# A change to a kernel

A Trainium2 kernel in raw Bass. Each change is traced through the code before it is run; then its result is given, and at the end why.

## The inputs

From the reference program:

~~~python
D_MODEL = 1024
BATCH = 1
SEQ = 512
DEPTH = 1
SB_HEADS = 8
SB_HEAD_DIM = 64
SB_WIDTH = SB_HEADS * SB_HEAD_DIM
SB_BLOCK = 128
GLA_HEADS = 4
GLA_DK = 64
GLA_DV = 128
GLA_KW = GLA_HEADS * GLA_DK
GLA_VW = GLA_HEADS * GLA_DV
GLA_RANK = 16
GLA_TAU = 16.0
GLA_CHUNK = 64
D_FF = 2816
CONV_WIDTH = 3
EPS = 1e-6
IN_SIZES = (SB_WIDTH, SB_WIDTH, SB_WIDTH,
            GLA_KW, GLA_KW, GLA_VW, GLA_VW,
            GLA_RANK,
            D_MODEL, D_MODEL)
IN_TOTAL = sum(IN_SIZES)
DEPTH_2 = 2
N_MIXERS = 2
N_A_LAYERS = (DEPTH_2 + 1) // 2
N_B_LAYERS = DEPTH_2 // 2
CHUNK = 128
GATE_WIDTH = D_MODEL
GATE_GROUPS = 8
GATE_GROUP_DIM = GATE_WIDTH // GATE_GROUPS
WINDOW_DILATIONS = ((128, 1), (512, 4), (2048, 16))
N_DIL_GROUPS = len(WINDOW_DILATIONS)
ATT_HEADS = 8
HEAD_DIM = 64
ATT_WIDTH = ATT_HEADS * HEAD_DIM
N_BUCKETS = 32
MAX_EXACT = N_BUCKETS // 2
REL_MAX_DISTANCE = max(w for w, _ in WINDOW_DILATIONS)
D_FF_2 = 4 * D_MODEL
NEG_INF = -1e30
def setup_inputs(seed=0):
    out = dict(first_inputs(seed))
    for name, value in second_inputs(seed + 1).items():
        if name != "x":
            out[name + "_2"] = value
    return out
def setup_inputs(seed=0):
    import zlib
    import numpy as np
    out = dict(_drawn_inputs(seed))
    spreads = {}
    factors = {'b_gate': 8.0,
     'b_alpha': 2.968,
     'gla_norm_g': 6.777,
     'norm_ffn_g': 3.176,
     'conv_b': 8.0,
     'a_ln_g_2': 2.889,
     'a_ln_b_2': 7.053}
    for name, (base, spread) in spreads.items():
        noise = np.random.default_rng([zlib.crc32(name.encode()), seed]).standard_normal(out[name].shape)
        drawn = base * np.exp(spread * noise) if base else spread * noise
        out[name] = __import__('jax').numpy.asarray(drawn.astype(out[name].dtype))
    for name, factor in factors.items():
        out[name] = (out[name] * factor).astype(out[name].dtype)
    return out
~~~

## The kernel

This version passes the check below. Parts that the changes do not touch are left out, as marked.

~~~python
import math
from contextlib import ExitStack
import numpy as np
import concourse.bass as bass
from concourse import mybir
F32 = mybir.dt.float32
F32R = mybir.dt.float32r
ALU = mybir.AluOpType
ACT = mybir.ActivationFunctionType
AX = mybir.AxisListType.X
P = 128
T = 512
D = 1024
KD = D // P
EPS = 1e-6
NT = T // P
# ... lines 17 to 25 left out
TAU = 16.0
NEG = -1e30
OFF_Q, OFF_K, OFF_V = 0, 512, 1024
OFF_GQ, OFF_GK, OFF_GV, OFF_GR, OFF_GA = 1536, 1792, 2048, 2560, 3072
OFF_G0 = 3088
OFF_G1 = OFF_G0 + D
GLA_PLAN = [("decay", 0), ("q", 0), ("cumulate", 0), ("k", 0), ("va", 0), ("scale", 0), ("vb", 0), ("gate", 0),
            ("turn", 0), ("gate", 1), ("states", 0), ("gate", 2), ("q", 1), ("outputs", 0), ("decay", 1), ("k", 1),
            ("norms", 0), ("cumulate", 1), ("normed", 0), ("va", 1), ("scale", 1), ("normed", 1), ("vb", 1), ("gate", 3),
            ("turn", 1), ("gate", 4), ("states", 1), ("gate", 5), ("gate", 6), ("outputs", 1), ("gate", 7), ("norms", 1)]
GLA_UNITS = [e for e in GLA_PLAN if e[0] in ("q", "k", "va", "vb", "gate")]
N_GLA, N_SB = len(GLA_UNITS), 24
SB_R, SB_G, SB_Q, SB_V, SB_PAIR = 3, 4, 6, 8, 6
STREAM = [("ga", 1), ("gla", N_GLA), ("sb", N_SB), ("branch", 8), ("wout", 8), ("ffin", 2 * KF), ("ffout", 3 * KD),
# ... lines 40 to 43 left out
U0 = {}
NU = 0
for _name, _n in STREAM:
    U0[_name] = NU
    NU += _n
A0 = {}
NA = 0
for _name, _n in [("ga", 1), ("gla", N_GLA), ("sb", N_SB), ("branch", 16), ("wout", 8), ("ffin", 2 * KF), ("ffout", 8),
                  ("cgu", 8), ("cgout", 8), ("up00", 16), ("down00", 8), ("up01", 16), ("down01", 8),
                  ("dil", 36), ("dilout", 16), ("up10", 16), ("down10", 8), ("up11", 16), ("down11", 8)]:
    A0[_name] = NA
# ... lines 55 to 77 left out
TICKS, LAG_T, LAG_V = 4, 2, 4
STEPS = 64
STEP_AT = {}
for _p in range(4):
# ... lines 82 to 93 stand in the diff
    return base if i is None else i * step + base
class Chain:
    def __init__(self, eng, sem):
        self.eng, self.sem, self.n, self.i, self.step = eng, sem, 0, None, 0
# ... lines 98 to 107 left out
def build(nc, wst, xT, prm, cst, wup, wsT, bs, lngb, rb, onehot, fdram, out, upto=None):
    es = ExitStack()
    with es:
        def sb(name, shape, dt=F32, st=es):
            return st.enter_context(nc.sbuf_tensor(name, shape, dt))
        def sem(name):
            return es.enter_context(nc.semaphore(name))
# ... lines 115 to 129 left out
        rtok = sb("rtok", [P, NT])
# ... lines 131 to 133 left out
        with ExitStack() as m1:
            o_gla = sb("o_gla", [P, 4, T], F32, m1)
            gate_a = sb("gate_a", [P, KD, T], F32, m1)
            with ExitStack() as m:
                ga = sb("ga", [16, T], F32, m)
                wu = sb("wu", [16, 2 * P], F32, m)
                smask = sb("smask", [P, T], F32, m)
# ... lines 141 to 150 left out
            with ExitStack() as m:
                sqk = sb("sqk", [P, 4, T], F32R, m)
                svf = sb("svf", [P, T], F32, m)
                svp = sb("svp", [P, 2, 2, NT, P], F32R, m)
# ... lines 155 to 167 left out
        with ExitStack() as m:
# ... lines 169 to 171 left out
            lgb = sb("lgb", [P, 2, D], F32, m)
            vt = sb("vt", [P, NT, D], F32, m)
            vr = sb("vr", [P, 2, NT, D], F32R, m)
# ... lines 175 to 178 left out
            st6 = sb("st6", [P, NT, 2, 6], F32, m)
            mv = sb("mv", [P, NT, 4], F32, m)
            rtm = lgb[:, :, 0:T]
# ... lines 182 to 185 left out
        with ExitStack() as m:
            oA = sb("oA", [P, NT, 4, ROW], F32, m)
            oB = sb("oB", [P, NT, 4, ROW], F32, m)
            oP = sb("oP", [P, NT, 4, ROW], F32, m)
# ... lines 190 to 194 left out
            cAB = sb("cAB", [P, 4, NT, 4, 2], F32, m)
            sb("behind_mlp", [P, 36 * T - 3 * NT * 4 * ROW - 23 * T - NT * 32], F32, m)
# ... lines 197 to 202 left out
        def gate(f):
# ... lines 204 to 208 left out
        def weigh(eng, p):
            return [eng.tensor_tensor(o, o, cAB[:, k, :, p, :].unsqueeze(3).to_broadcast([P, NT, 2, DH]), ALU.mult)
                    for k, o in ((k, tile[:, :, p, 0:DEN].rearrange("p t (x d) -> p t x d", d=DH)) for k, tile in ((1, oA), (2, oP)))]
        def hl(tile, k):
            return tile[:, 0, k, :], tile[:, 1, k, :]
        s_raw = [sem("raw0_loaded"), sem("raw1_loaded")]
        s_hi = sem("unit_hi_done")
        s_split = sem("unit_split_done")
        s_unit = sem("unit_multiplied")
        s_par = sem("params_loaded")
        s_h0 = sem("h_loaded")
        s_con = sem("constants_made")
        s_free = sem("acc_bank_free")
        s_xhi = sem("x_hi_done")
        s_x = sem("x_split_done")
        s_sqd = sem("square_done")
        s_ss = sem("square_summed")
# ... lines 226 to 228 left out
        s_r = sem("operand_split_done")
# ... lines 230 to 232 left out
        s_gat = sem("gla_scores_copied")
        s_gdm = sem("decay_multiplied")
        s_gdc = sem("decay_vector_done")
# ... lines 236 to 241 stand in the diff
        s_gac = sem("gla_scalar_done")
        s_gpo = sem("gla_masked")
        s_sqk = sem("sb_qk_split")
# ... lines 245 to 255 left out
        s_cld = sem("chunk_gating_params_loaded")
# ... lines 257 to 311 left out
        def _(pe):
# ... lines 313 to 319 left out
            def x_tile(k):
                return xhi[:, k, :], xlo[:, k, :]
            def dense(u, a, groups, xs, i=None, us=0, as_=0, tick=None, banks=(0, 1)):
                flat = [(g, t) for g, ts in enumerate(groups) for t in ts]
                for n, (g, (j, t, k)) in enumerate(flat):
                    if n == 0 or flat[n - 1][1][0] != j:
                        unit_ready(u + j, i, us)
                    first = n == 0 or flat[n - 1][0] != g
                    end = n + 1 == len(flat) or flat[n + 1][0] != g
                    if first:
                        acc_wait(a + g - (len(banks) - 2), i, as_)
                    ins = mm3(pe, bank(banks[(a + g) % len(banks)]), w_tile((u + j) % SLOTS, t), xs(k), first, end)
                    if n + 1 == len(flat) or flat[n + 1][1][0] != j:
                        ins.then_inc(s_unit, 1)
                    if tick and n % 2:
                        tick(n // 2)
            def full(n_units):
                return [[(j, k, k) for k in range(UT)] for j in range(n_units)]
            def fresh(xs, made, count):
                def tile(k):
                    pe.wait_ge(made, count + k + 1)
                    return xs(k)
                return tile
            def loop(name, turns, nu, groups, xs, made, count, before=None):
                u, a, g = U0[name], A0[name], len(groups)
                assert nu % SLOTS == 0 and g % 2 == 0
                dense(u, a, groups[:1], fresh(xs, made, count))
                if before:
                    norm(before)
                dense(u, a + 1, groups[1:], xs)
                with pe.Fori(1, turns, 1) as i:
                    dense(u, a, groups, xs, i, nu, g)
            def norm(name):
                pe.wait_ge(s_ss, S0[name] + KD)
                pe.matmul(bank(7), ones, ssum[:, :], start=True, stop=True).then_inc(s_nmm, 1)
            pe.wait_ge(s_con, 2)
            pe.wait_ge(s_par, 64)
            norm("start")
            pe.wait_ge(s_x, KD)
            dense(U0["ga"], A0["ga"], full(1), x_tile)
            def decay(p):
                pe.wait_ge(s_gdv, 5 if p else 1)
                pe.matmul(bank(7), wu[:, p * P:(p + 1) * P], ga[:, :], start=True, stop=True).then_inc(s_gdm, 1)
            def turn(p):
                pe.wait_ge(s_free, A0["gla"] + GLA_UNITS.index(("vb", p)) + 1)
                pe.wait_ge(s_gdc, 3 * p + 3)
# ... lines 366 to 368 left out
                for n, src in enumerate((gt[:, 7, :], gf[:, 2, :], gf[:, 3, :])):
                    for t in range(NT):
                        ins = pe.transpose(bank(2 + n)[:, t * P:(t + 1) * P], src[:, t * P:(t + 1) * P], ident)
                    ins.then_inc(s_gpe, 1)
                for x in range(2):
                    r = slice(64 * x, 64 * x + 64)
                    for t in range(NT):
# ... lines 376 to 389 left out
            def outputs(p):
                pe.wait_ge(s_gdv, 1 + 8 * p + 6)
                for x in range(2):
                    r = slice(64 * x, 64 * x + 64)
                    for t in range(NT):
# ... lines 395 to 406 left out
            for what, p in GLA_PLAN:
                if (what, p) in GLA_UNITS:
                    n = GLA_UNITS.index((what, p))
                    dense(U0["gla"] + n, A0["gla"] + n, full(1), x_tile)
                elif what == "decay":
                    decay(p)
# ... lines 413 to 420 left out
            def branch(n, count):
                if n == 1:
                    pe.wait_ge(s_free, A0["branch"])
                    pe.wait_ge(s_sac, 19)
                    pe.wait_ge(s_r, R0["osb"])
                for j in range(n - 1, n - 1 + count):
                    dense(U0["branch"] + j, A0["branch"] + 2 * j, [[(0, 4 * m + k, k) for k in range(4)] for m in range(2)],
                          (lambda k: ogla_pair(k)) if j < 4 else x_tile, banks=BRANCH_BANKS)
            pe.wait_ge(s_gdv, 17)
            pe.wait_ge(s_gac, 4)
            for p in range(4):
                u, a = U0["sb"] + SB_PAIR * p, A0["sb"] + SB_PAIR * p
                V, A = 8 * p, 5 * p
                def units(j, n=1):
                    dense(u + j, a + j, full(n), x_tile)
# ... lines 436 to 487 left out
            pe.wait_ge(s_r, R0["y"])
# ... lines 489 to 498 left out
            for f in range(2):
                for j in range(4):
                    u = U0["cgv"] + 4 * f + j
                    unit_ready(u)
                    for kk in range(2):
                        k = 2 * j + kk
                        if f == 0:
                            pe.wait_ge(s_x, X0["final1"] + k + 1)
# ... lines 507 to 524 left out
            pe.wait_ge(s_r, R0["ug"])
# ... lines 526 to 542 left out
            def mlp(layer, before):
                m_t = lambda k: hl(mh, k)
                for half in range(2):
                    loop(f"up{layer}{half}", 4, 4, full(4), x_tile, s_x, X0[before], None if half else before)
# ... lines 547 to 549 left out
                    loop(f"down{layer}{half}", 2, 8, groups, m_t, s_r, R0[f"up{layer}{half}"])
# ... lines 551 to 598 left out
            def outputs_turned(j, b):
                for t in range(NT):
                    ins = pe.transpose(bank(b)[:, t * P:(t + 1) * P], oA[:, t, j, 0:DEN], ident)
                ins.then_inc(s_otr, 1)
            def attend(k, q):
                if k and k % 3 == 0 and q == 1:
                    v = k // 3 - 1
                    pe.wait_ge(s_free, A0["dil"] + k)
                    if v:
                        pe.wait_ge(s_dvs, v)
                    for t in range(NT):
                        src = dvf[:, t * P:(t + 1) * P] if v % 3 == 0 else dvf[:, t::4]
                        ins = pe.transpose(bank(7)[:, t * P:(t + 1) * P], src, ident)
                    ins.then_inc(s_dtv, 1)
                n = STEP_AT.get(TICKS * k + q)
                if n is None:
# ... lines 615 to 621 stand in the diff
                if OUT_AT <= n < OUT_AT + KD:
                    m = n - OUT_AT
                    pe.wait_ge(s_r, R0["dilo"] + 3)
                    for k in range(3):
# ... lines 626 to 628 left out
                        if k == 0:
                            acc_wait(A0["dilout"] + m)
                        ins = mm3(pe, bank((A0["dilout"] + m) % 2), w_tile(u % SLOTS, f), out_pair(k), k == 0, k == 2)
# ... lines 632 to 634 left out
                        ins.then_inc(s_dop, 1)
                if n == TRANSPOSE_AT:
                    pe.wait_ge(s_pmr, 3)
# ... lines 638 to 644 stand in the diff
                xs = x_tile if k else fresh(x_tile, s_x, X0["down01"])
                dense(U0["dil"] + k, A0["dil"] + k, full(1), xs, tick=lambda q: attend(k, q))
                if k == 0:
                    norm("down01")
            for tick in range(TICKS * 36, LAST_TICK):
                attend(tick // TICKS, tick % TICKS)
            pe.wait_ge(s_mrg, 1)
            outputs_turned(3, 2)
            pe.wait_ge(s_r, R0["up10"])
            u = U0["dilout"] + 3
            unit_ready(u)
            for m in range(KD):
                acc_wait(A0["dilout"] + KD + m)
                ins = mm3(pe, bank((A0["dilout"] + m) % 2), w_tile(u % SLOTS, m), out_pair(3), True, True)
# ... lines 659 to 664 left out
        def _(act):
# ... lines 666 to 674 left out
            def x_hi(m, xn, g, sn, i=None, s=0, mi=None):
                hm = h[:, m, :]
                if sn >= 2:
                    act.wait_ge(s_ss, at(sn - 1, i, s))
                if g is not None:
                    act.activation(xhi[:, m, :], hm, ACT.Copy, scale=par[:, 8 * g + m:8 * g + m + 1] if mi is None else
                                   par[:, bass.ds(mi + 8 * g, 1)]).then_inc(s_xhi, 1)
                elif i is not None:
                    act.wait_ge(s_h0, 16 * KD)
                act.activation(sq[:, sn % 2, :], hm, ACT.Square).then_inc(s_sqd, 1)
            def rms(name):
                act.wait_ge(s_nmm, N0[name] + 1)
                act.activation(rtmp[:, :], bank(7), ACT.Sqrt, bias=eps[:, 0:1], scale=1.0 / D).then_inc(s_nsq, 1)
            def residual(name, turns, nu, ng, g, first=0):
                u, a, sn = U0[name], A0[name], S0[first]
# ... lines 690 to 694 left out
                        act.wait_ge(s_free, at(a + m + 1, i, ng))
                        x_hi(i * ng + m, None, g, sn + m, i, ng, i * ng + m)
                rms(first)
            act.dma_start(par[:, :], prm).then_inc(s_par, 16)
            act.dma_start(con[:, :, :], cst[:, 0:4 * P].rearrange("p (a b) -> p a b", a=4)).then_inc(s_par, 16)
            for m in range(KD):
                act.dma_start(h[:, m, :], xT[m]).then_inc(s_h0, 16)
            act.dma_start(wu[:, :], wup).then_inc(s_par, 16)
            act.dma_start(smask[:, :], cst[:, 4 * P:4 * P + T]).then_inc(s_par, 16)
            act.wait_ge(s_par, 64)
            act.wait_ge(s_h0, 16 * KD)
            act.wait_ge(s_con, 2)
            for m in range(KD):
                x_hi(m, None, G_MIX, m)
                if m < LOOK:
                    hi(m - LOOK)
            rms("start")
            hi(0)
            for what, p in GLA_PLAN:
                if (what, p) in GLA_UNITS:
                    hi(U0["gla"] + GLA_UNITS.index((what, p)))
                elif what == "decay":
# ... lines 717 to 721 left out
                    chain(act.activation(gt[:, 1, :], gt[:, 1, :], ACT.Exp, scale=-1.0))
                    act.activation(gt[:, 1, :], gt[:, 1, :], ACT.Ln, bias=1.0).then_inc(s_gad, 1)
                elif what == "cumulate":
# ... lines 725 to 727 left out
                    act.activation(gt[:, 4, :], gt[:, 2, :], ACT.Exp, scale=1 / TAU)
                    act.activation(gt[:, 5, :], gt[:, 2, :], ACT.Exp, scale=-1 / TAU)
                    act.activation(gt[:, 6, :], gt[:, 3, :], ACT.Exp, scale=1 / TAU).then_inc(s_gad, 1)
                elif what == "norms":
                    for x in range(2):
                        act.wait_ge(s_gpe, 11 * p + 10 + x)
                        act.activation(gatt[:, x, :], bank(2 + x), ACT.Sqrt, bias=eps[:, 0:1], scale=1.0 / VG).then_inc(s_gac, 1)
            for j in range(3):
                hi(U0["sb"] + j)
            for p in range(4):
                u = U0["sb"] + SB_PAIR * p
                V, E = 8 * p, 6 * p
                def softplus(x):
# ... lines 741 to 745 left out
                    chain(act.activation(sl[:, :], sl[:, :], ACT.Exp, scale=-1.0))
# ... lines 747 to 754 left out
                act.wait_ge(s_free, A0["sb"] + SB_PAIR * p + SB_R + 1)
# ... lines 756 to 766 left out
            act.wait_ge(s_free, A0["branch"])
            for j in range(KD):
                if j:
                    hi(U0["branch"] + j)
                for m in range(2):
                    f = 2 * j + m
                    g, b = (gate(KD + f), 1) if j < 4 else (gate(f - KD), 0)
# ... lines 774 to 785 left out
            if run["cg"]:
                act.dma_start(wsf[:, :, :], wsT).then_inc(s_cld, 16)
                act.dma_start(bsb[:, :, :], bs.partition_broadcast(P)).then_inc(s_cld, 16)
                act.dma_start(lgb[:, :, :], lngb.partition_broadcast(P)).then_inc(s_cld, 16)
# ... lines 790 to 797 left out
            for f in range(2):
# ... lines 799 to 804 left out
                for t in range(NT):
                    act.activation(vt[:, t, f * T:(f + 1) * T], bank(CG_BANKS[f][t]), ACT.Gelu, scale=rtok[:, t:t + 1]).then_inc(s_cac, 1)
            act.wait_ge(s_cdv, 3)
            for t in range(NT):
                act.activation(mv[:, t, 2:3], mv[:, t, 1:2], ACT.Sqrt, bias=eps[:, 0:1]).then_inc(s_cac, 1)
            for m in range(KD):
                hi(U0["cgu"] + m)
                act.wait_ge(s_free, A0["cgu"] + m + 1)
                act.activation(uf[:, m, :], uf[:, m, :], ACT.Gelu).then_inc(s_cac, 1)
            residual("cgout", 2, 4, 4, G_MLP2, "cgout")
            def mlp(layer, g):
                for half in range(2):
                    up, dn = f"up{layer}{half}", f"down{layer}{half}"
                    k0 = 32 * layer + 16 * half
                    with act.Fori(0, 4, 1) as i:
                        for m in range(4):
                            hi(U0[up] + m, i, 4)
                            act.wait_ge(s_free, at(A0[up] + m + 1, i, 4))
# ... lines 823 to 837 left out
                    else:
                        for m in range(KD):
                            hi(U0[dn] + 2 * m)
                            hi(U0[dn] + 2 * m + 1)
                            act.wait_ge(s_free, A0[dn] + m + 1)
# ... lines 843 to 851 left out
            def permute(p0, p1):
                act.wait_ge(s_dof, 4 * p1)
                for t in range(NT):
                    act.dma_start(oP[:, t, p0:p1, :], oB[96 - 32 * t:P - 32 * t, :, p0:p1, :]).then_inc(s_perm, 16)
# ... lines 856 to 860 left out
            def attend(k, q):
                n = STEP_AT.get(TICKS * k + q)
                if n is None:
                    return
                if LAG_T <= n < STEPS + LAG_T:
# ... lines 866 to 871 left out
                if n < STEPS:
# ... lines 873 to 877 left out
                        act.wait_ge(s_dtr, n - 3)
                    act.activation(dp[:, n % 4, c0:], dl[:, n % 4, c0:], ACT.Exp, bias=o[:, tt, p, NMAX + x:NMAX + x + 1],
# ... lines 880 to 885 stand in the diff
                    factors(0, 0, 3)
            for k in range(36):
                hi(U0["dil"] + k)
                for q in range(TICKS):
# ... lines 890 to 896 stand in the diff
                    hi(U0["dilout"] + 3)
                act.wait_ge(s_free, A0["dilout"] + KD + m + 1)
# ... lines 899 to 904 left out
        def _(dve):
            chain = Chain(dve, s_dch)
            def lo(u, i=None, s=0):
# ... lines 908 to 911 left out
                dve.tensor_tensor(wlo[:, n % SLOTS, :], raw[:, n % 2, :], whi[:, n % SLOTS, :].bitcast(F32),
                                  ALU.subtract).then_inc(s_split, 1)
            def x_lo(m, xn, g, i=None, s=0, mi=None):
                dve.wait_ge(s_xhi, at(xn + 1, i, s))
                gain = par[:, 8 * g + m:8 * g + m + 1] if mi is None else par[:, bass.ds(mi + 8 * g, 1)]
                dve.scalar_tensor_tensor(xlo[:, m, :], h[:, m, :], gain, xhi[:, m, :].bitcast(F32), ALU.mult,
                                         ALU.subtract).then_inc(s_x, 1)
# ... lines 919 to 922 left out
            def split(hi_, lo_, src, sem_=None):
                chain(dve.tensor_copy(hi_, src))
                ins = dve.tensor_tensor(lo_, src, hi_.bitcast(F32), ALU.subtract)
                if sem_ is None:
                    chain(ins)
                else:
                    ins.then_inc(sem_, 1)
            def residual(name, turns, nu, ng, g):
                u, a = U0[name], A0[name]
                step = nu // ng
                with dve.Fori(0, turns, 1) as i:
                    for m in range(ng):
# ... lines 935 to 938 left out
                        dve.tensor_tensor(hm, hm, bank((a + m) % 2), ALU.add).then_inc(s_free, 1)
                        if g is not None:
                            x_lo(i * ng + m, X0[name] + m, g, i, ng, i * ng + m)
            def rows(u, a, dst, mul=rbc, op0=None, i=None, us=0):
                dve.wait_ge(s_unit, at(u + 1, i, us))
                dve.tensor_tensor(dst, bank(a % 2), mul[:, :], ALU.mult).then_inc(s_free, 1)
            dve.wait_ge(s_par, 64)
            dve.tensor_copy(trir[:, :, :], con[:, 1:3, :]).then_inc(s_con, 1)
            dve.wait_ge(s_h0, 16 * KD)
            for m in range(KD):
                x_lo(m, m, G_MIX)
                if m < LOOK:
                    lo(m - LOOK)
            inverse_rms("start")
            lo(0)
            rows(U0["ga"], A0["ga"], gt[:, 0, :])
            dve.wait_ge(s_free, 1)
            dve.tensor_copy(ga[:, :], gt[0:16, 0, :]).then_inc(s_gdv, 1)
            def normed(f):
# ... lines 958 to 960 left out
                dve.scalar_tensor_tensor(o, o, par[:, C_GG + f:C_GG + f + 1], gatt[:, f % 2, :], ALU.mult, ALU.mult).then_inc(s_gdn, 1)
            for what, p in GLA_PLAN:
                E = 11 * p
                if (what, p) in GLA_UNITS:
                    n = GLA_UNITS.index((what, p))
                    lo(U0["gla"] + n)
                    rows(U0["gla"] + n, A0["gla"] + n, gate(p) if what == "gate" else gf[:, ("q", "k", "va", "vb").index(what), :])
                elif what == "cumulate":
                    ba = par[:, C_BA + p:C_BA + p + 1]
                    dve.wait_ge(s_gad, 2 * p + 1)
                    chain(dve.tensor_scalar(gt[:, 0, :], bank(7), ba, 0.0, ALU.add, ALU.min))
                    chain(dve.tensor_tensor(gt[:, 0, :], gt[:, 0, :], gt[:, 1, :], ALU.subtract))
                    cum = gt[:, 2, :]
                    dve.tensor_tensor_scan(cum, smask[:, :], gt[:, 0, :], 0.0, ALU.mult, ALU.add).then_inc(s_gdc, 1)
# ... lines 975 to 977 left out
                    dve.tensor_tensor(gt[:, 3, :].rearrange("p (n c) -> p n c", c=GCH), lastc, c3, ALU.subtract).then_inc(s_gdc, 1)
                elif what == "scale":
                    dve.wait_ge(s_gad, 2 * p + 2)
                    dve.wait_ge(s_free, A0["gla"] + GLA_UNITS.index(("k", p)) + 1)
                    chain(dve.scalar_tensor_tensor(gt[:, 0, :], gf[:, 0, :], DH ** -0.5, gt[:, 4, :], ALU.mult, ALU.mult))
                    split(gqk[:, 0, :], gqk[:, 1, :], gt[:, 0, :])
                    chain(dve.tensor_tensor(gt[:, 1, :], gf[:, 1, :], gt[:, 5, :], ALU.mult))
                    split(gqk[:, 2, :], gqk[:, 3, :], gt[:, 1, :])
                    dve.tensor_tensor(gt[:, 7, :], gf[:, 1, :], gt[:, 6, :], ALU.mult).then_inc(s_gdc, 1)
                elif what == "turn":
                    for n in range(3):
                        dve.wait_ge(s_gpe, E + 1 + n)
                        split(gtok[:, 2 * n, :], gtok[:, 2 * n + 1, :], bank(2 + n), s_gdv)
# ... lines 991 to 993 left out
                elif what == "states":
                    for x in range(2):
                        r = slice(64 * x, 64 * x + 64)
                        dve.wait_ge(s_gpe, E + 6 + x)
                        for n in range(1, 8):
# ... lines 999 to 1001 left out
                            else:
                                chain(dve.scalar_tensor_tensor(gst[r, n, :], gst[r, n - 1, :], gt[r, 4, n * GCH - 1:n * GCH], ds,
                                                               ALU.mult, ALU.add))
                    split(gstr[:, 0, 1:8, :], gstr[:, 1, 1:8, :], gst[:, 1:8, :], s_gdv)
                    for x in range(2):
                        dve.wait_ge(s_gpo, 2 * p + x + 1)
                        split(gatr[:, 2 * x, :], gatr[:, 2 * x + 1, :], gatt[:, x, :], s_gdv)
                elif what == "outputs":
                    for x in range(2):
# ... lines 1011 to 1013 left out
                        dve.tensor_tensor(gatt[:, x, :], o, o, ALU.mult).then_inc(s_gdv, 1)
                elif what == "normed":
                    normed(p)
            def qk(u, a, p):
                for j in range(2):
# ... lines 1019 to 1023 left out
                    dve.scalar_tensor_tensor(dst, bank((a + j) % 2), DH ** -0.5 if j == 0 else 1.0, rbc[:, :], ALU.mult,
                                             ALU.mult).then_inc(s_free, 1)
                    dve.wait_ge(s_free, a + j + 1)
                    split(sqk[:, 2 * j, :], sqk[:, 2 * j + 1, :], dst, s_sqk)
            qk(U0["sb"], A0["sb"], 0)
            lo(U0["sb"] + 2)
            rows(U0["sb"] + 2, A0["sb"] + 2, svf[:, :])
            for p in range(4):
                u, a = U0["sb"] + SB_PAIR * p, A0["sb"] + SB_PAIR * p
# ... lines 1033 to 1040 left out
                for x in range(2):
                    d = slice(64 * x, 64 * x + 64)
                    chain(dve.tensor_copy(svp[:, 0, x, :, d], vv[:, :, d]))
                    ins = dve.tensor_tensor(svp[:, 1, x, :, d], vv[:, :, d], svp[:, 0, x, :, d].bitcast(F32), ALU.subtract)
# ... lines 1045 to 1048 left out
                def softplus(x):
                    dve.wait_ge(s_sac, A + 1 + x)
                    dve.scalar_tensor_tensor(ssp[:, x, :], bank(2 + 3 * x, 3)[:, 0:CW], 0.0, sl[:, :], ALU.max,
                                             ALU.add).then_inc(s_sdv, 1)
# ... lines 1053 to 1090 left out
            for j in range(KD):
# ... lines 1092 to 1095 left out
                for m in range(2):
# ... lines 1097 to 1099 left out
                    dve.tensor_tensor(g, g, bank(BRANCH_BANKS[a % 4]), ALU.mult).then_inc(s_free, 1)
# ... lines 1101 to 1106 left out
                if j == 1:
                    output()
                    dve.wait_ge(s_sdv, 32)
                    for k in range(4):
                        split(xhi[:, k, :], xlo[:, k, :], o_sb[:, k, :], s_r)
# ... lines 1112 to 1118 left out
            with dve.Fori(0, KF // 2, 1) as i:
                chain.loop(i, 2 * 4)
                for m in range(2):
                    u, a = U0["ffin"] + 2 * m, A0["ffin"] + 2 * m
# ... lines 1123 to 1127 left out
                    chain(dve.tensor_scalar(t, apad[:, 2:], tap(2), tap(3), ALU.mult, ALU.add))
                    chain(dve.scalar_tensor_tensor(t, apad[:, 1:T + 1], tap(1), t, ALU.mult, ALU.add))
                    dve.scalar_tensor_tensor(t, apad[:, 0:T], tap(0), t, ALU.mult, ALU.add).then_inc(s_cv, 1)
# ... lines 1131 to 1134 left out
                    chain(dve.tensor_tensor(gl[:, m, :], gl[:, m, :], gs[:, :], ALU.mult))
                    k = i * 2 + m
                    split(hid[:, 0, k, :], hid[:, 1, k, :], gl[:, m, :], s_r)
# ... lines 1138 to 1141 left out
            for m in range(KD):
                dve.scalar_tensor_tensor(h[:, m, :], h[:, m, :], par[:, 8 * G_FIN + m:8 * G_FIN + m + 1], rbc[:, :],
                                         ALU.mult, ALU.mult).then_inc(s_cv, 1)
# ... lines 1145 to 1158 left out
            for t in range(NT):
# ... lines 1160 to 1162 left out
            split(wsr[:, 0, :, :], wsr[:, 1, :, :], wsf[:, :, :], s_cdv)
            dve.wait_ge(s_cld, 48)
            for f in range(2):
# ... lines 1166 to 1168 left out
                for t in range(NT):
                    dve.wait_ge(s_cac, NT * f + t + 1)
                    chain(dve.bn_stats(st6[:, t, f, :], vt[:, t, f * T:(f + 1) * T]))
            for t in range(NT):
                ins = dve.bn_aggr(mv[:, t, 0:2], st6[:, t, :, :].rearrange("p a b -> p (a b)"))
                if t < NT - 1:
                    chain(ins)
                else:
                    ins.then_inc(s_cdv, 1)
            def layer_norm(t):
# ... lines 1179 to 1193 stand in the diff
                b4 = bank(2 + g % 4).rearrange("p (t c) -> p t c", c=P)
                m4 = rtm[:, g % 2, :].rearrange("p (t c) -> p t c", c=P)
                row = bsb[:, g:g + 1, :].to_broadcast([P, NT, P])
                dve.tensor_tensor(m4, b4, row, ALU.add).then_inc(s_cdv, 1)
                dve.wait_ge(s_cdv, 4 + g)
                chain(dve.tensor_tensor(rtm[:, g % 2, :], uf[:, g, :], rtm[:, g % 2, :], ALU.mult))
                split(ugh[:, g, :], ugl[:, g, :], rtm[:, g % 2, :], s_r)
            residual("cgout", 2, 4, 4, G_MLP2)
            inverse_rms("cgout")
            def mlp(layer, g):
                for half in range(2):
                    up, dn = f"up{layer}{half}", f"down{layer}{half}"
                    k0 = 32 * layer + 16 * half
                    with dve.Fori(0, 4, 1) as i:
                        chain.loop(i, 4)
                        for m in range(4):
                            lo(U0[up] + m, i, 4)
                            dve.wait_ge(s_unit, at(U0[up] + m + 1, i, 4))
                            dve.scalar_tensor_tensor(mr[:, m % 2, :], bank((A0[up] + m) % 2), 0.0, rbc[:, :], ALU.max,
                                                     ALU.mult).then_inc(s_free, 1)
                            dve.wait_ge(s_ms, at(k0 + m + 1, i, 4))
                            k = i * 4 + m
                            split(mh[:, 0, k, :], mh[:, 1, k, :], ms[:, m % 2, :], s_r)
# ... lines 1217 to 1224 left out
                    else:
                        for m in range(KD):
# ... lines 1227 to 1230 left out
                            dve.tensor_tensor(hm, hm, bank((A0[dn] + m) % 2), ALU.add).then_inc(s_free, 1)
# ... lines 1232 to 1244 left out
            def out_of_bank(k):
                p, g, j = k // 9, k // 3 % 3, k % 3
                u, a = U0["dil"] + k, A0["dil"] + k
# ... lines 1248 to 1253 left out
                dve.scalar_tensor_tensor(back, bank(a % 2), DH ** -0.5 if j == 0 else 1.0, rbc[:, :], ALU.mult,
                                         ALU.mult).then_inc(s_free, 1)
# ... lines 1256 to 1258 left out
                split(dqk[:, g, 2 * j, :], dqk[:, g, 2 * j + 1, :], dst, s_dqk)
            def merge(x, p0, p1):
# ... lines 1261 to 1267 left out
                chain(dve.tensor_tensor(c(1), c(0), nA, ALU.subtract))
                dve.tensor_tensor(c(2), c(0), nB, ALU.subtract).then_inc(s_min, 1)
                dve.wait_ge(s_mex, x + 1)
                chain(dve.tensor_tensor(dA, dA, c(1), ALU.mult))
                chain(dve.tensor_tensor(dB, dB, c(2), ALU.mult))
                chain(dve.tensor_tensor(dA, dA, dB, ALU.add))
                chain(dve.reciprocal(c(3), dA))
                chain(dve.tensor_tensor(c(1), c(1), c(3), ALU.mult))
                ins = dve.tensor_tensor(c(2), c(2), c(3), ALU.mult)
# ... lines 1277 to 1282 left out
                ins = dve.tensor_tensor(oA[:, :, p0, 0:DEN], oA[:, :, p0, 0:DEN], oP[:, :, p0, 0:DEN], ALU.add)
                ins.then_inc(s_mrg, 1)
            def add_part(m, part):
# ... lines 1286 to 1289 left out
                if part and m == 0:
                    dve.wait_ge(s_free, A0["dilout"] + KD)
                dve.tensor_tensor(h[:, m, :], h[:, m, :], bank((A0["dilout"] + m) % 2), ALU.add).then_inc(s_free, 1)
            def outputs_split(j, b):
                dve.wait_ge(s_otr, j + 1)
                b3 = bank(b).rearrange("p (t q) -> p t q", q=P)[:, :, ::-1]
# ... lines 1296 to 1302 stand in the diff
                        dve.wait_ge(s_dpv, 16 * (v // 3) - (0 if v % 3 else 8))
                    split(dvt[:, v % 3, 0, :], dvt[:, v % 3, 1, :], bank(7), s_dvs)
                n = STEP_AT.get(TICKS * k + q)
                if n is None:
                    return
                if n < STEPS:
# ... lines 1309 to 1315 left out
                    chain(dve.tensor_tensor(dl[:, n % 4, c0:], bank(2 + n % 2)[:, c0:256], bias[:, 2 * p + x, b0 + c0:b0 + 256], ALU.add))
                    dve.tensor_reduce(o[:, tt, p, NMAX + x:NMAX + x + 1], dl[:, n % 4, c0:], AX, ALU.max, negate=True).then_inc(s_dlg, 1)
                if LAG_T <= n < STEPS + LAG_T:
                    m = n - LAG_T
                    c0 = 0 if m % 4 or m // 8 % 2 else 128
# ... lines 1321 to 1327 stand in the diff
                    o3 = bank(6)[:, 0:256].rearrange("p (t d) -> p t d", d=DH)
                    o = oB[:, ::-1] if part else oA
                    dve.tensor_copy(o[:, :, p, x * DH:(x + 1) * DH], o3).then_inc(s_dof, 1)
                if n in OUT_UNITS:
                    lo(U0["dilout"] + OUT_UNITS.index(n))
                if OUT_AT < n <= OUT_AT + KD:
                    add_part(n - OUT_AT - 1, 0)
                if n == MERGE_AT:
                    merge(0, 0, 3)
                if n in SPLIT_AT:
                    j = SPLIT_AT.index(n)
                    outputs_split(j, (0, 1, 7)[j])
            dve.wait_ge(s_bld, 64)
            for k in range(37):
                for q in range(TICKS):
# ... lines 1343 to 1347 left out
            for tick in range(TICKS * 37, LAST_TICK):
                attend(tick // TICKS, tick % TICKS)
# ... lines 1350 to 1363 left out
            for m in range(KD):
                dve.scalar_tensor_tensor(h[:, m, :], h[:, m, :], par[:, 8 * G_FIN2 + m:8 * G_FIN2 + m + 1], rbc[:, :],
                                         ALU.mult, ALU.mult).then_inc(s_fin, 1)
        @block.gpsimd
        def _(pool):
            chain = Chain(pool, s_pch)
            def sum_squares(name):
                for m in range(KD):
# ... lines 1372 to 1375 left out
                    else:
                        pool.wait_ge(s_ss, n)
                        ins = pool.tensor_tensor(ssum[:, :], ssum[:, :], sq[:, n % 2, :], ALU.add)
# ... lines 1379 to 1381 left out
            for p in range(2):
                for x in range(2):
                    pool.wait_ge(s_gat, 2 * p + x + 1)
                    a3 = gatt[:, x, :].rearrange("p (t c) -> p t c", c=P)
                    chain(pool.affine_select(out=a3, in_=a3, pattern=[[0, NT], [1, P]], compare_op=ALU.is_ge, fill=0.0,
# ... lines 1387 to 1390 left out
            for p in range(4):
                for n in range(4):
# ... lines 1393 to 1397 left out
                    for c in range(NT):
# ... lines 1399 to 1402 left out
            for f in range(KD):
                pool.wait_ge(s_free, A0["branch"] + KD + f + 1)
                if f >= 2:
                    pool.wait_ge(s_r, R0["y"] + f - 1)
                pool.tensor_tensor(yf[:, f % 2, :], gate(f), gate(KD + f), ALU.add).then_inc(s_yad, 1)
# ... lines 1408 to 1411 left out
            if run["cg"]:
                pool.wait_ge(s_cld, 48)
# ... lines 1414 to 1419 stand in the diff
            if not run["mlp0"]:
                return
# ... lines 1422 to 1425 left out
            for p in range(3):
# ... lines 1427 to 1429 left out
                pool.tensor_tensor(o, o, oP[:, :, p, 0:DEN], ALU.add).then_inc(s_pmr, 1)
# ... lines 1431 to 1464 left out
def stream(a):
    w = a["w_in"][0]
    out = [units(w[:, OFF_GA:OFF_GA + P])]
    first = {"q": lambda p: OFF_GQ + P * p, "k": lambda p: OFF_GK + P * p, "va": lambda p: OFF_GV + 2 * P * p,
             "vb": lambda p: OFF_GV + 2 * P * p + P, "gate": lambda f: OFF_G0 + P * f}
# ... lines 1470 to 1527 left out
~~~

## The check

Each version is built for the chip and then run in the instruction-level simulator with its race detector on. The run must end, and the outputs must be finite and agree with the reference within bounds. A version can fail by a data race, a semaphore race, a deadlock, NaN or inf, wrong values, a read of memory that it has not written, or a refusal by the build. The simulator fills memory that was never written with NaN and refuses most reads of bytes that still belong to an earlier tile.

## Change 1, to the kernel above

~~~diff
--- before.py
+++ after.py
@@ -82,12 +82,12 @@
     for _s in range(8):
         STEP_AT[TICKS * (9 * _p + 3) + 3 * _s] = 16 * _p + _s
         STEP_AT[TICKS * (9 * _p + 9) + (3 * _s // 2 if _p < 3 else _s)] = 16 * _p + 8 + _s
-for _s in range(LAG_V):
-    STEP_AT[TICKS * 36 + 8 + _s] = STEPS + _s
-LAST_TICK = TICKS * 36 + 8 + LAG_V
 PERMUTE_AT, MERGE_AT = 52, 53
-TRANSPOSE_AT, SPLIT_AT, OUT_AT = 56, (56, 57, 58), 59
-OUT_UNITS = (57, 63, 66)
+TRANSPOSE_AT, SPLIT_AT, OUT_AT = 56, (57, 57, 58), 62
+for _s in range(STEPS, OUT_AT + KD + 1):
+    STEP_AT[TICKS * 36 + 8 + _s - STEPS] = _s
+LAST_TICK = TICKS * 36 + 8 + OUT_AT + KD + 1 - STEPS
+OUT_UNITS = (58, OUT_AT + 4, OUT_AT + 7)
 def step_of(n):
     return n // 16, n // 8 % 2, n // 4 % 2, n % 4
 def at(base, i=None, step=0):
@@ -236,6 +236,8 @@
         s_gad = sem("decay_scalar_done")
         s_gdn = sem("gla_outputs_normed")
         s_yad = sem("branches_added")
+        s_lnd = sem("v_normalized")
+        s_lng = sem("v_gain_applied")
         s_svz = sem("sb_values_zeroed")
         s_gpe = sem("gla_multiplied")
         s_gdv = sem("gla_vector_done")
@@ -615,7 +617,7 @@
                     return
                 if LAG_T <= n < STEPS + LAG_T:
                     turned(n - LAG_T)
-                if n >= LAG_V:
+                if LAG_V <= n < STEPS + LAG_V:
                     sums(n - LAG_V)
                 if n < STEPS:
                     logits(n)
@@ -638,7 +640,7 @@
                     pe.wait_ge(s_free, A0["dil"] + 36)
                     for j in range(2):
                         outputs_turned(j, j)
-                if n == TRANSPOSE_AT + 1:
+                if n == TRANSPOSE_AT + 2:
                     pe.wait_ge(s_dvs, 12)
                     outputs_turned(2, 7)
             for k in range(36):
@@ -880,6 +882,8 @@
                                    accum_out=o[:, tt, p, DEN + x:DEN + x + 1]).then_inc(s_dac, 1)
                 if n == PERMUTE_AT:
                     permute(0, 3)
+                if n == STEPS + LAG_V - 1:
+                    permute(3, 4)
                 if n in OUT_UNITS:
                     hi(U0["dilout"] + OUT_UNITS.index(n))
                 if n == MERGE_AT:
@@ -890,7 +894,6 @@
                     attend(k, q)
             for tick in range(TICKS * 36, LAST_TICK):
                 attend(tick // TICKS, tick % TICKS)
-            permute(3, 4)
             factors(1, 3, 4)
             for m in range(KD):
                 if m == 1:
@@ -1179,15 +1182,16 @@
                 dve.wait_ge(s_cac, 8 + t + 1)
                 v = vt[:, t, :]
                 chain(dve.reciprocal(mv[:, t, 3:4], mv[:, t, 2:3]))
-                chain(dve.tensor_scalar(v, v, mv[:, t, 0:1], mv[:, t, 3:4], ALU.subtract, ALU.mult))
-                chain(dve.tensor_tensor(v, v, lgb[:, 0, :], ALU.mult))
-                chain(dve.tensor_tensor(v, v, lgb[:, 1, :], ALU.add))
-                split(vr[:, 0, t, :], vr[:, 1, t, :], v, s_r)
+                dve.tensor_scalar(v, v, mv[:, t, 0:1], mv[:, t, 3:4], ALU.subtract, ALU.mult).then_inc(s_lnd, 1)
             for m in range(KD):
                 lo(U0["cgu"] + m)
                 rows(U0["cgu"] + m, A0["cgu"] + m, uf[:, m, :])
-                if m % 2 == 0:
-                    layer_norm(m // 2)
+                if m < NT:
+                    layer_norm(m)
+                if m >= NT:
+                    t = m - NT
+                    dve.wait_ge(s_lng, t + 1)
+                    split(vr[:, 0, t, :], vr[:, 1, t, :], vt[:, t, :], s_r)
             for g in range(KD):
                 dve.wait_ge(s_cpe, 2 + g)
                 dve.wait_ge(s_cac, 12 + g + 1)
@@ -1296,7 +1300,7 @@
                 o_hi, o_lo = (o.rearrange("p (t q) -> p t q", q=P) for o in out_pair(j))
                 split(o_hi, o_lo, b3, s_r)
             def attend(k, q):
-                if k and k % 3 == 0 and q == 2:
+                if k and k % 3 == 0 and q == (1 if k == 36 else 2):
                     v = k // 3 - 1
                     dve.wait_ge(s_dtv, v + 1)
                     if v >= 3:
@@ -1321,7 +1325,7 @@
                     dve.wait_ge(s_dhi, m + 1)
                     dve.tensor_tensor(dpt[:, m % 4, 1, c0:], bank(4 + m % 2)[:, c0:256], dpt[:, m % 4, 0, c0:].bitcast(F32),
                                       ALU.subtract).then_inc(s_dsp, 1)
-                if n >= LAG_V and n % 4 == 3:
+                if LAG_V <= n < STEPS + LAG_V and n % 4 == 3:
                     m = n - LAG_V
                     p, part, x, t = step_of(m)
                     dve.wait_ge(s_dpv, m + 1)
@@ -1414,6 +1418,12 @@
                 pool.affine_select(out=wsf[:, :, :], in_=wsf[:, :, :], pattern=[[0, KD], [1, P]], compare_op=ALU.is_ge, fill=0.0,
                                    base=0, channel_multiplier=-1).then_inc(s_cpo, 1)
             sum_squares("final1")
+            pool.wait_ge(s_cld, 48)
+            for t in range(NT):
+                v = vt[:, t, :]
+                pool.wait_ge(s_lnd, t + 1)
+                chain(pool.tensor_tensor(v, v, lgb[:, 0, :], ALU.mult))
+                pool.tensor_tensor(v, v, lgb[:, 1, :], ALU.add).then_inc(s_lng, 1)
             if not run["cg"]:
                 return
             sum_squares("cgout")
~~~

### Trace

1. The hunks, in the diff's order.
 - Constants: `TRANSPOSE_AT, SPLIT_AT, OUT_AT` go from 56, (56, 57, 58), 59 to 56, (57, 57, 58), 62. `STEP_AT`'s tail, `LAST_TICK` and `OUT_UNITS` are now derived from `OUT_AT`.
 - Two new semaphores, `s_lnd` and `s_lng`.
 - PE: `sums` gets an upper guard, and the transposes of output 2 (bank 7) move from step 57 to step 58.
 - ACT: `permute(3, 4)` moves from after the loop to step `STEPS + LAG_V - 1`.
 - DVE: `layer_norm` keeps only the normalisation. The split into `vr` moves to `m` = 4..7, behind `s_lng`.
 - DVE `attend`: the value split for `k == 36` runs at `q` = 1. The `oA`/`oB` copy gets an upper guard.
 - GpSimd: gain and bias of `vt` from `lgb`, between `s_lnd` and `s_lng`.

2. The tail of the schedule. `range(STEPS, OUT_AT + KD + 1)` is 64..70, placed at ticks 144 + 8 + 0..6 = 152..158. `LAST_TICK` = 144 + 8 + 62 + 8 + 1 - 64 = 159, so all seven ticks run. Steps 56..63 come from the `_p` = 3 line, at ticks 144 + 0..7 = 144..151. No tick collides. `OUT_AT <= n < OUT_AT + KD` is 62..69 on PE, and `OUT_AT < n <= OUT_AT + KD` is 63..70 on DVE. Every one of these steps exists. `OUT_UNITS` = (58, 66, 69) has three distinct values, so `.index(n)` gives 0, 1, 2. This part closes.

3. The guards. `LAG_V <= n < STEPS + LAG_V` is 4..67, so `sums` sees m = 0..63 and no m above 63. The DVE copy at `n % 4 == 3` sees n = 7, 11, .. 67, which is sixteen `s_dof` increments. Steps 68..70 now exist for other work, but the guard stops at exactly the old last step. This closes.

4. ACT `permute(3, 4)` at step 67 waits `s_dof` for 4 * 4 = 16. DVE raises the sixteenth at its own step 67, in the `tensor_copy` that precedes that step's `add_part`. Does ACT owe DVE anything for step 67 after the permute? The `Exp` of steps below 64 and the `turned` work for m up to 63 (step 67) are printed before the permute. The `hi` for unit 1 is at step 66, also before. This closes so far as DVE reaches step 67, which step 7 below examines.

5. The value split at `k == 36`. PE in `attend(36, 1)` waits `s_free` for `A0["dil"] + 36` and `s_dvs` for 11, then transposes into bank 7 and raises `s_dtv` to 12. DVE at tick 145 waits `s_dtv` for 12, then `s_dpv` for 16 * 3 - 0 = 48. The sums for m = 47 are issued by PE at step 51, long before tick 145. The split raises `s_dvs` to 12. PE at step 58 (tick 146) waits `s_dvs` for 12 and then overwrites bank 7. The order on bank 7 is transpose, DVE read, transpose, with a semaphore at each edge. This closes.

6. The layer norm moved in part to GpSimd. DVE's `tensor_scalar` writes `vt[:, t, :]` and raises `s_lnd`; pool waits `t + 1`, multiplies under `chain`, adds, and raises `s_lng`; DVE waits `t + 1` for t = `m - NT` = 0..3 and splits into `vr`. The operands are fp32 tiles in SBUF, so the GpSimd ban on PSUM is not touched. `lgb` was loaded under `s_cld`, and pool waits 48.
 `rtm = lgb[:, :, 0:T]` aliases the gains, and DVE writes `rtm` in the `g` loop. Can pool still be reading the gains then? DVE has waited `s_lng` for 4 at `m` = 7, before `g` = 0, so the fourth add has completed. The `vr` splits still give four `s_r` increments in order of t. DVE waits for t = 0 only at `m` = 4, after `s_lnd` was raised for all four t, and pool's earlier `sum_squares("final1")` belongs to the phase before. No cycle appears.

7. The splits of the turned outputs, with the new `SPLIT_AT` = (57, 57, 58). PE at step 56 runs `for j in range(2): outputs_turned(j, j)`, so `s_otr` reaches 2 with outputs 0 and 1 in banks 0 and 1. At step 58 it reaches 3. The DVE lines are:
 `if n in SPLIT_AT:`
 `    j = SPLIT_AT.index(n)`
 `    outputs_split(j, (0, 1, 7)[j])`
 By hand: n = 56 is not in the tuple. At n = 57 the test is true and `.index(57)` returns the first position, 0, so `outputs_split(0, 0)` runs once. At n = 58 `.index(58)` is 2, so `outputs_split(2, 7)` runs. Does any line run j = 1? The test is an `if`, not a loop over positions, each step number occurs at one tick, and no hunk alters these three lines. With the former (56, 57, 58) the indices were 0, 1, 2. Now `outputs_split(1, 1)` is never issued, and `out_pair(1)` gets no data.

8. The consequence on `s_r`. Each call ends with `split(o_hi, o_lo, b3, s_r)`, one increment. PE at n = 62 runs `pe.wait_ge(s_r, R0["dilo"] + 3)`. The passing schedule met that wait with the three splits j = 0, 1, 2, so the base stands for the count before the first of them. Now only `R0["dilo"] + 2` is reached.
 Could a later `s_r` increment fill the gap? The fourth output is turned on PE by `outputs_turned(3, 2)`, issued only after the loop to `LAST_TICK`. `outputs_split(3, ..)` on DVE waits `s_otr` for 4, which that call alone supplies. Later MLP splits are behind matmuls that PE has not issued. PE stands at step 62 before any of them.

9. The other engines then stop too. DVE needs step 62's product for `add_part(0, 0)` at step 63; its own waits are left out, but even past that it cannot pass `s_otr` for 4. ACT waits at step 67 at the latest, because `s_dof` 16 needs PE's sums at steps 63..67. No engine can raise `s_r`, so the cycle is closed on every schedule.

10. Weighing. The GpSimd layer norm and the bank 7 reuse are ordered by `s_lnd`/`s_lng` and by `s_dvs` 12. The repeated 57 in `SPLIT_AT` loses one split through `.index`, and PE's wait at step 62 is then short by one for ever. Wrong values from `out_pair(1)` cannot come first, because the matmul that would read it stands behind the unmet wait. The forecast is a deadlock, certain on every schedule.

Verdict before the run: it deadlocks (chance of passing: 3 in 100).

### Result

The version deadlocked.

~~~text
DeadlockException: Deadlock detected!
simulate(): machine quiescent with 6 timeline(s) still parked — deadlock:
  Core 0: DVE waits for PE, PE waits for DVE.
  The program has branches, so an instruction said to be still to come may never run.
  Core 0: DVE is stuck at I-13520 (EventSemaphore, just before kernel.py:1320): dilated_logits_multiplied (Sem155) is 63 and must be >= 64. PE I-7318 (Matmult, kernel.py:297) would add 1, but comes 24 instructions after I-7291, where PE is stuck.
  Core 0: PE is stuck at I-7291 (EventSemaphore, just before kernel.py:295): operand_split_done (Sem116) is 84 and must be >= 85. DVE I-13585 (TensorTensor, kernel.py:928) would add 1, but comes 34 instructions after I-13520, where DVE is stuck; 8 more instructions would add to it.
  Core 0: SP is stuck at I-14366 (FusedRegOps, just before kernel.py:308): unit_split_done (Sem103) is 253 and must be >= 254. DVE I-13539 (TensorTensor, kernel.py:915) would add 1, but comes 10 instructions after I-13520, where DVE is stuck; 31 more instructions would add to it.
  Core 0: PL is stuck at I-14304 (TensorCopy, kernel.py:1379): square_done (Sem111) is 48 and must be >= 49. ACT I-10568 (Activation, kernel.py:686) would add 1, but comes 20 instructions after I-10540, where ACT is stuck; 15 more instructions would add to it.
  Core 0: ACT is stuck at I-10540 (EventSemaphore, just before kernel.py:873): dilated_transposed (Sem164) is 61 and must be >= 62. PE I-7304 (Matmult, kernel.py:582) would add 1, but comes 12 instructions after I-7291, where PE is stuck; 2 more instructions would add to it.
~~~

## Trying a fix

Steps 7 and 8 of the trace found it: the missing `outputs_split(1, 1)` leaves PE, at its step 62 wait, with `operand_split_done` 84 where 85 is needed. DVE's next increment lies beyond its own wait for 64. The repair must issue every position of `SPLIT_AT`, the repeated 57 included.

~~~diff
--- before.py
+++ after.py
@@ -1339,7 +1339,7 @@
                 if n == MERGE_AT:
                     merge(0, 0, 3)
-                if n in SPLIT_AT:
-                    j = SPLIT_AT.index(n)
-                    outputs_split(j, (0, 1, 7)[j])
+                for j in range(3):
+                    if n == SPLIT_AT[j]:
+                        outputs_split(j, (0, 1, 7)[j])
             dve.wait_ge(s_bld, 64)
             for k in range(37):
~~~

DVE now issues splits 0 and 1 at step 57 and split 2 at step 58, so `s_r` gains the third increment before PE's step 62. Outputs 0 and 1 were turned at PE step 56, and output 2 at 58, so each wait on `s_otr` can be met. The remaining risk is the tail after step 62, which the deadlock hid: the earlier `permute(3, 4)` and the shifted `OUT_UNITS`. Their printed orders look closed. Chance of passing: 88 in 100.

The patched version passed the check.

The run confirms that, with the third split issued, PE's wait at step 62 is met and the tail after it completes; the patched version was not run on a chip. The patch cures the fault and gives up no part of the change: two splits stay at step 57. Restoring distinct entries in `SPLIT_AT` would be another place to mend. Taking the stopped wait for PE's step-62 one rests on the left-out `R0` table.

## Why change 1 failed

A lookup by `.index(n)` under one `if` acts on one position per distinct step. The rule comes from the code. Before the change the same lines were safe, because the entries of (56, 57, 58) are distinct.

A chip would hang too: the Trainium skill's page on debugging hangs names unsatisfiable semaphore waits as a cause.

The trace in hindsight. The forecast of a deadlock was right. Step 7 decided it, by running `.index(57)` by hand; step 8 turned it into a wait short by one.

Step 4 is false in "`turned` work for m up to 63 (step 67)": `LAG_T` is 2, so m = 63 falls at step 65. Its conclusion is unaffected.

Step 8's base for `R0["dilo"]` was inferred, as the table is left out; 84 against 85 and the pass of the patched version support it. Step 9 left the exact stopping places of DVE and ACT open. The message puts DVE at logits 64 and ACT at `dilated_transposed` 62, before either the `s_otr` wait or step 67.

The gain and bias on GpSimd, the value split at `q` = 1 and the earlier `permute(3, 4)` stayed in the patched version, and it passed.

To carry over. When a schedule tuple is looked up by `.index(n)` under a single `if n in`, check that its entries stay distinct after retiming, and count the increments that each later wait still receives.
